# A change to a kernel

A Trainium2 kernel in Tile. Each change is traced through the code before it is run; then its result is given, and at the end why.

## The inputs

From the reference program:

~~~python
D_MODEL = 1024
BATCH = 1
SEQ = 2048
DEPTH = 1
GRID_W = 64
CTX_LEN = 256
D_HYENA = 512
D_GLA = D_MODEL - D_HYENA
GLA_HEADS = 4
GLA_DK = D_GLA // 2
GLA_DV = D_GLA
GLA_HEAD_DK = GLA_DK // GLA_HEADS
GLA_HEAD_DV = GLA_DV // GLA_HEADS
GATE_RANK = 16
GATE_NORMALIZER = 16.0
GLA_CHUNK = 64
SHORT_CONV = 3
FILTER_EMB = 33
FILTER_BANDS = (FILTER_EMB - 1) // 2
FILTER_HIDDEN = 64
FAST_DECAY_PCT = 0.3
SLOW_DECAY_PCT = 1.5
DECAY_TARGET = 1e-2
D_FF = 4 * D_MODEL
EPS = 1e-6
PROJ_WIDTHS = (3 * D_HYENA, GLA_DK, GLA_DK, GLA_DV, GLA_DV, GATE_RANK, GATE_RANK)
PROJ_SPLITS = tuple(int(s) for s in np.cumsum(PROJ_WIDTHS)[:-1])
N_IN = sum(PROJ_WIDTHS)
kernel_name = 'hybrid_hyena_gla_prefix_dit'
_drawn_inputs = setup_inputs
def setup_inputs(seed: int = 0) -> dict:
    key = jax.random.key(seed)
    ks = jax.random.split(key, 29)
    D = D_MODEL
    L = DEPTH
    def nrm(i, shape, scale):
        return scale * jax.random.normal(ks[i], shape, jnp.float32)
    return {
        'x': nrm(0, (BATCH, SEQ, D), 1.0),
        'c': nrm(1, (BATCH, D), 1.0),
        'ctx': nrm(2, (BATCH, CTX_LEN, D), 1.0),
        'c_ctx': nrm(3, (D,), 1.0),
        'w_ada': nrm(4, (L, D, 6 * D), 0.5 * D ** -0.5),
        'b_ada': nrm(5, (L, 6 * D), 0.02),
        'norm_mix': 1.0 + nrm(6, (L, D), 0.05),
        'norm_mlp': 1.0 + nrm(7, (L, D), 0.05),
        'w_in': nrm(8, (L, D, N_IN), D ** -0.5),
        'conv_w': nrm(9, (L, SHORT_CONV, 3 * D_HYENA), SHORT_CONV ** -0.5),
        'conv_b': nrm(10, (L, 3 * D_HYENA), 0.02),
        'filt_w1': nrm(11, (L, FILTER_EMB, FILTER_HIDDEN), FILTER_EMB ** -0.5),
        'filt_b1': nrm(12, (L, FILTER_HIDDEN), 0.1),
        'filt_w2': nrm(13, (L, FILTER_HIDDEN, FILTER_HIDDEN), FILTER_HIDDEN ** -0.5),
        'filt_b2': nrm(14, (L, FILTER_HIDDEN), 0.1),
        'filt_w3': nrm(15, (L, FILTER_HIDDEN, FILTER_HIDDEN), FILTER_HIDDEN ** -0.5),
        'filt_b3': nrm(16, (L, FILTER_HIDDEN), 0.1),
        'filt_freq': 1.0 + nrm(17, (L, FILTER_HIDDEN), 0.1),
        'filt_wout': nrm(18, (L, FILTER_HIDDEN, 2 * D_HYENA), FILTER_HIDDEN ** -0.5),
        'hyena_bias': nrm(19, (L, D_HYENA), 0.5),
        'gk_w_fwd': nrm(20, (L, GATE_RANK, GLA_DK), GATE_RANK ** -0.5),
        'gk_b_fwd': nrm(21, (L, GLA_DK), 0.1),
        'gk_w_bwd': nrm(22, (L, GATE_RANK, GLA_DK), GATE_RANK ** -0.5),
        'gk_b_bwd': nrm(23, (L, GLA_DK), 0.1),
        'gla_norm': 1.0 + nrm(24, (L, GLA_HEAD_DV), 0.05),
        'w_out': nrm(25, (L, D, D), D ** -0.5),
        'w_mlp1': nrm(26, (L, D, D_FF), D ** -0.5),
        'w_mlp2': nrm(27, (L, D_FF, D), D_FF ** -0.5),
        'norm_final': 1.0 + nrm(28, (D,), 0.05),
    }
def setup_inputs(seed=0):
    import zlib
    import numpy as np
    out = dict(_drawn_inputs(seed))
    spreads = {}
    factors = {'ctx': 6.812,
     'c_ctx': 8.0,
     'conv_b': 3.144,
     'gk_w_fwd': 3.499,
     'gk_b_fwd': 8.0,
     'gk_w_bwd': 3.904,
     'gk_b_bwd': 8.0,
     'gla_norm': 8.0,
     'norm_mlp': 3.457}
    for name, (base, spread) in spreads.items():
        noise = np.random.default_rng([zlib.crc32(name.encode()), seed]).standard_normal(out[name].shape)
        drawn = base * np.exp(spread * noise) if base else spread * noise
        out[name] = __import__('jax').numpy.asarray(drawn.astype(out[name].dtype))
    for name, factor in factors.items():
        out[name] = (out[name] * factor).astype(out[name].dtype)
    return out
~~~

## The kernel

This version passes the check below. Parts that the changes do not touch are left out, as marked.

~~~python
import math
from contextlib import ExitStack
from itertools import islice
import numpy as np
import concourse.bass as bass
from concourse import mybir
from concourse._compat import with_exitstack
F32 = mybir.dt.float32
F32R = mybir.dt.float32r
I32 = mybir.dt.int32
AF = mybir.ActivationFunctionType
ALU = mybir.AluOpType
PSUM = bass.MemoryType.PSUM
DRAM = bass.MemoryType.DRAM
P = 128
D = 1024
T = 2048
TC = 256
KD = D // P
DH = 512
NH = 4
FF = 4096
L = 4096
# ... lines 24 to 29 left out
def constants():
    f4 = np.float32
    c = {}
    c["ident"] = np.eye(P, dtype=f4)
    t = np.linspace(0.0, 1.0, T, dtype=f4)
    w = (f4(2.0 * math.pi) * np.arange(T, dtype=f4) / f4(T)).astype(f4)
    fr = np.linspace(1e-4, 15, 16, dtype=f4)
    ang = (w[:, None] * fr[None, :]).astype(f4)
    z = np.concatenate([t[:, None], np.cos(ang), -np.sin(ang)], axis=1).astype(f4)
    m = np.minimum(T - np.arange(T), T - 1)
    c["zt"] = np.ascontiguousarray(np.concatenate([z.T, z[m].T], axis=0))
# ... lines 41 to 44 left out
    tk = np.concatenate([t[32 * j + r], t[np.minimum(T - (32 * j + r), T - 1)]], axis=0)
# ... lines 46 to 51 left out
    kr = np.stack([np.arange(32), np.where(np.arange(32) == 0, 32, np.arange(32) + 32)], axis=1).reshape(64)
# ... lines 53 to 55 left out
    c["dft_k"] = ka.reshape(128, 128).astype(f4)
# ... lines 57 to 59 left out
    c["dft_u"] = ua.reshape(128, 256).astype(f4)
# ... lines 61 to 63 left out
    for k in range(1, 32):
        th = 2 * np.pi * np.outer(n2, k + 64 * np.arange(64)) / L
        co, si = np.cos(th), np.sin(th)
# ... lines 67 to 70 left out
        ib[k, :64, :64] = co.T
        ib[k, 64:, :64] = -si.T
        ib[k, :64, 64:] = si.T
        ib[k, 64:, 64:] = co.T
    for i in range(63):
        h = 0 if i < 31 else 64
        f = 64 * (i + 1) if i < 31 else 32 + 64 * (i - 31)
        th = 2 * np.pi * n2 * f / L
        fb[0, h:h + 64, i] = np.cos(th)
        fb[0, h:h + 64, 64 + i] = -np.sin(th)
        ib[0, i, h:h + 64] = 2 * np.cos(th)
        ib[0, 64 + i, h:h + 64] = -2 * np.sin(th)
# ... lines 83 to 95 left out
    c["dft_y"] = ia.reshape(128, 64).astype(f4)
    mf = np.ones((P, 512), f4)
    mf[:, 0::64] = 0.0
    c["reset"] = mf
    s = (np.arange(P) % 64)[:, None, None]
    q = np.arange(64)[None, None, :]
    af = np.broadcast_to((s <= q), (P, 8, 64)).reshape(P, 512)
    ab = np.broadcast_to((s >= q), (P, 8, 64)).reshape(P, 512)
    c["attm"] = np.ascontiguousarray(np.stack([af, ab], axis=1).astype(np.int32))
    return c
SILC, B_ADA, NMIX, NMLP, CONVW, CONVB, HB, GKB, FLT, TKC, IDC, NPRM = (
    0, 16, 64, 72, 80, 116, 128, 132, 136, 140, 172, 300)
def layout(x):
# ... lines 109 to 113 left out
    col = lambda v: v.reshape(-1, P).T
    prm = np.zeros((P, NPRM), f4)
    for at, v in ((SILC, x["c"]), (SILC + 8, x["c_ctx"]), (B_ADA, x["b_ada"]), (NMIX, x["norm_mix"]),
# ... lines 117 to 119 left out
        prm[:, at:at + v.shape[1]] = v
    for i, nm in enumerate(("filt_b1", "filt_b2", "filt_b3", "filt_freq")):
        prm[:64, FLT + i] = prm[64:, FLT + i] = x[nm][0]
    prm[:, TKC:TKC + 32] = c["tk"]
    prm[:, IDC:IDC + P] = c["ident"]
    o["prm"] = prm
    fpk = np.zeros((P, 1536), f4)
    for i, nm in enumerate(("filt_w1", "filt_w2", "filt_w3")):
        w = x[nm][0]
        n = w.shape[0]
        fpk[0:n, i * P:i * P + 64] = w
        fpk[n:2 * n, i * P + 64:(i + 1) * P] = w
    fpk[:64, 384:896] = x["filt_wout"][0][:, :DH]
    fpk[64:, 384:896] = x["filt_wout"][0][:, DH:]
    fpk[:, 896:1024] = c["dft_k"]
    fpk[:, 1024:1536] = c["negdelta"]
    o["fpk"] = fpk
    gw = np.zeros((P, 2, 256), f4)
    for i in range(4):
        gw[32 * i:32 * i + 16, 0] = x["gk_w_fwd"][0]
        gw[32 * i + 16:32 * i + 32, 1] = x["gk_w_bwd"][0]
    o["gw"] = gw
    blk = lambda w: np.ascontiguousarray(w.reshape(-1, P, w.shape[1]).transpose(1, 0, 2))
    wa = x["w_ada"][0]
    o["wada1"] = np.stack([blk(wa[:, i * 256:(i + 1) * 256]) for i in range(8)])
    o["wada2"] = np.stack([blk(wa[:, 2 * D + i * P:2 * D + (i + 1) * P]) for i in range(32)])
    wi = x["w_in"][0]
    o["wi_vg"] = np.stack([blk(wi[:, 2048 + i * 264:2048 + (i + 1) * 264]) for i in range(4)])
    two = lambda a, b: np.concatenate([blk(wi[:, a:a + P]), blk(wi[:, b:b + P])], axis=2)
# ... lines 149 to 158 stand in the diff
W = dict(filt=14.0, n0=0.74, ms=4, m0=0.3, mpe=5, ma=1.6, mb=0.1, ctx=70.0, kern=80.0, c_norm=0.5, c_gap=5.0,
         c_proj=2.7, c_gate=1.0, k_gen=1.0, k_turn=0.86, k_gap=1.51, conv=80.0, u=1.0, k=1.0, y=1.0, att=127.0,
         start=0.03, pd=0.9, scan=1.5, wts=3.4, outs=3.18, back=0.78, sq=2, wo=5.53, end=8.98, warm=14)
def staged(n, *stages, w=1.0):
    m = len(stages)
    for t in range(n + m - 1):
        for k in range(m):
            if stages[k] and 0 <= t - k < n:
                stages[k](t - k)
        yield w
def run(*streams):
    live = [[e[0], e[1], e[2] if len(e) > 2 else 0.0] for e in streams]
    while live:
        s = min(live, key=lambda e: e[2])
        try:
            s[2] += next(s[0]) / s[1]
        except StopIteration:
            live.remove(s)
@with_exitstack
def hybrid_block(ctx: ExitStack, tc, a, out, dbg=None):
    nc = tc.nc
    dma = nc.sync.dma_start
    mm = nc.tensor.matmul
    tr = nc.tensor.transpose
    act = nc.scalar.activation
    dve = nc.vector
    gps = nc.gpsimd
    def probe(name, ap):
        if dbg is not None and name in dbg:
            dma(dbg[name], ap)
    def mm3(ps, lh, ll, rh, rl, first, last):
        mm(ps, lh, rh, start=first, stop=False)
        mm(ps, lh, rl, start=False, stop=False)
        mm(ps, ll, rh, start=False, stop=last)
    def split(hi, lo, src):
        nc.scalar.copy(hi, src)
        dve.tensor_sub(lo, src, hi.bitcast(F32))
    dr = ctx.enter_context(tc.tile_pool(name="dram", bufs=1, space=DRAM))
    d_s = dr.tile([32, 128, DH], F32, name="d_s")
    d_s0 = dr.tile([1, DH], F32, name="d_s0")
    d_q = dr.tile([2, 256, T], F32, name="d_q")
    d_ki = dr.tile([2, 256, T], F32, name="d_ki")
    d_kt = dr.tile([NH, P, 16, 2, 64], F32, name="d_kt")
    d_dec = dr.tile([2, 256, 32], F32, name="d_dec")
    d_v = dr.tile([T, 512], F32, name="d_v")
    d_og = dr.tile([T, 512], F32, name="d_og")
    d_u = dr.tile([DH, T], F32, name="d_u")
# ... lines 206 to 212 stand in the diff
    def sb(name, side="left", stack=ctx):
        return stack.enter_context(tc.tile_pool(name=name, bufs=1, side=side, reuse_waits="tile"))
    cp = sb("const")
    prm = cp.tile([P, NPRM], F32, name="prm")
    dma(prm[:], a["prm"])
    ident = prm[:, IDC:IDC + P]
    mhalf = cp.tile([P, 8], F32, name="mhalf")
    gps.memset(mhalf[:], -0.5)
    ones = cp.tile([P, P], F32, name="ones")
    gps.memset(ones[:], 1.0)
    sil = cp.tile([P, 16], F32, name="sil")
    mod = cp.tile([P, 16, 2], F32, name="mod")
    scl = cp.tile([P, 2, 8], F32, name="scl")
    mod2 = cp.tile([P, 32], F32, name="mod2")
    scl2 = cp.tile([P, 8], F32, name="scl2")
    normc = cp.tile([P, 4], F32, name="normc")
    s0 = cp.tile([P, NH, P], F32, name="s0")
    ua = cp.tile([P, 256], F32, name="ua")
    iy = cp.tile([P, 64], F32, name="iy")
    def rstd_of(pool, ss, n, scale, tag):
        v = pool.tile([P, n], F32, tag=tag, bufs=4, name=tag)
        gps.tensor_scalar(v[:], ss, scale, EPS, op0=ALU.mult, op1=ALU.add)
        gps.tensor_tensor(v[:], v[:], mhalf[:, 0:n], op=ALU.pow)
        return v
    e1 = ctx.enter_context(ExitStack())
    wp = sb("wp", stack=e1)
    sp = sb("sp", stack=e1)
    hpa = sb("hta", stack=e1)
    def ht_block(pool):
        return [pool.tile([P, KD, 512], F32R, tag=t, bufs=1, name=t) for t in ("hth", "htl")]
    def load_w(src):
        n = src.shape[-1]
        hi = wp.tile([P, KD, 264], F32R, tag="whi", bufs=2, name="whi")
        lo = wp.tile([P, KD, 264], F32R, tag="wlo", bufs=2, name="wlo")
        for h in range(2):
            raw = wp.tile([P, 4, 264], F32, tag="raw", bufs=1, name="raw")
            ks = slice(4 * h, 4 * h + 4)
            dma(raw[:, :, 0:n], src[:, ks, :])
            split(hi[:, ks, 0:n], lo[:, ks, 0:n], raw[:, :, 0:n])
        return hi, lo
    gw = wp.tile([P, 2, 256], F32, name="gw")
    def gate_chain(pool, d, j, z, n, mask):
# ... lines 255 to 257 left out
        act(t1[:, 0:n], z, AF.Abs, bias=b)
        act(t1[:, 0:n], t1[:, 0:n], AF.Exp, scale=-1.0)
        act(t1[:, 0:n], t1[:, 0:n], AF.Ln, bias=1.0)
        dve.tensor_scalar(lg[:, 0:n], z, b, 0.0, op0=ALU.add, op1=ALU.min)
        gps.tensor_sub(lg[:, 0:n], lg[:, 0:n], t1[:, 0:n])
        st = 1 if d == 0 else -1
        dve.tensor_tensor_scan(t1[:, 0:n][:, ::st], mask, lg[:, 0:n][:, ::st], 0.0, op0=ALU.mult, op1=ALU.add)
# ... lines 265 to 267 left out
    def norm_in(src, nt, junk):
        xs = []
        for i in range(nt):
            xt = sp.tile([P, D], F32, tag="xt", bufs=4, name="xt")
            dma(xt[:], src[i * P:(i + 1) * P, :])
            ss = sp.tile([P, 1], F32, tag="ss", bufs=4, name="ss")
            act(junk, xt[:], AF.Square, accum_out=ss[:])
            rs = rstd_of(sp, ss[:], 1, 1.0 / D, "rs")
            dve.tensor_scalar(xt[:], xt[:], rs[:], None, op0=ALU.mult)
            xs.append(xt)
        return xs
    def norm_out(xs, hi, lo, s):
        n = len(xs) * P
        for k in range(KD):
            pp = pt("xp")
            for i, xt in enumerate(xs):
                tr(pp[:, i * P:(i + 1) * P], xt[:, k * P:(k + 1) * P], ident)
            tt = sp.tile([P, 512], F32, tag="tt", bufs=2, name="tt")
            act(tt[:, 0:n], pp[:, 0:n], AF.Identity, bias=mod[:, k, s:s + 1], scale=scl[:, s, k:k + 1])
            dve.tensor_copy(hi[:, k, 0:n], tt[:, 0:n])
            dve.tensor_sub(lo[:, k, 0:n], tt[:, 0:n], hi[:, k, 0:n].bitcast(F32))
            yield W["c_norm"]
    def flat(t):
        return t[:].rearrange("p k n -> p (k n)")[:, 0:D]
    act(sil[:], prm[:, SILC:SILC + 16], AF.Silu)
    with ExitStack() as ek:
        xp = sb("xp", stack=ek)
        kp = sb("kp", side="right", stack=ek)
        g = kp.tile([P, T], F32, name="g")
        fpk = kp.tile([P, 1536], F32, name="fpk")
        dma(fpk[:, 0:384], a["fpk"][:, 0:384])
        wo, ka, nd = fpk[:, 384:896], fpk[:, 896:1024], fpk[:, 1024:1536]
        sqa = kp.tile([P, 512], F32, name="sqa")
        def kt_(tag, name):
            return kp.tile([P, DH], F32, tag=tag, bufs=2, name=name)
        zrow = kp.tile([1, 256], F32, name="zrow")
        gps.memset(zrow[:], 0.0)
        fb = kp.tile([P, 4], F32, name="fb")
        dve.tensor_scalar(fb[:, 3:4], prm[:, FLT + 3:FLT + 4], 1.0 / TWO_PI, None, op0=ALU.mult)
        dve.tensor_scalar(fb[:, 0:3], prm[:, FLT:FLT + 3], fb[:, 3:4], None, op0=ALU.mult)
        first_in, fs = {}, {}
        warm = pt("warm")
        for i in range(W["warm"]):
            mm(warm[:, 0:P], ones[:], ones[:], start=True, stop=True)
        def load_zt():
            zt = kp.tile([66, T], F32, tag="za0", bufs=1, name="zt")
            for i in range(4):
                sl = slice(i * 512, (i + 1) * 512)
                dma(zt[:, sl], a["zt"][:, sl])
                first_in[i] = zt[:, sl]
        def f1(t):
            l, i = divmod(t, 4)
            pp = pt("pf")
            mm(pp[:], fpk[0:66 if l == 0 else P, l * P:(l + 1) * P], first_in[i], start=True, stop=True)
            ar = kt_(("ka", "kb")[t % 2], "ar")
            act(ar[:], pp[:], AF.Identity, bias=fb[:, l:l + 1], scale=fb[:, 3:4])
            fs[t] = ar
        def f2(t):
            ar = fs[t]
            nn = kt_(("kc", "kd")[t % 2], "nn")
            dve.tensor_scalar(nn[:], ar[:], MAGIC, None, op0=ALU.add)
            dve.scalar_tensor_tensor(nn[:], nn[:], -MAGIC, ar[:], op0=ALU.add, op1=ALU.subtract)
            fs[t] = nn
        def f3(t):
            l, i = divmod(t, 4)
            nn = fs.pop(t)
            first_in[i] = nn[:] if l < 2 else g[:, i * 512:(i + 1) * 512]
            act(first_in[i], nn[:], AF.Sin, scale=-2.0 * PI_LO)
        pmt = pt("pmt")
        def load_ada(j, tag):
            wt = wp.tile([P, KD, 264], F32R, tag=tag, bufs=2, name="wada")
            wf = wt[:].rearrange("p k n -> p (k n)").bitcast(F32)[:, 0:2048].rearrange("p (k n) -> p k n", k=KD)
# ... lines 340 to 342 left out
        def mod_pe(js):
            for j in js:
                wf = load_ada(j, "whi")
                pm = pt("pm")
                for k in range(KD):
                    mm(pm[0:2, 0:256], sil[:, k::8], wf[:, k, :], start=(k == 0), stop=(k == 7))
                    if k == 3:
                        yield 1.7
                mr = kp.tile([2, 256], F32, tag="mr", bufs=2, name="mr")
                nc.scalar.copy(mr[:], pm[0:2, 0:256])
                yield 1.7
                for m in range(2):
                    tr(pmt[:, 4 * j + 2 * m:4 * j + 2 * m + 2], mr[:, m * P:(m + 1) * P], ident[0:2, 0:2])
        def mod_dve(js):
            for j in js:
                wf = load_ada(j, "wlo")
                for s in range(2):
                    ac = xp.tile([P, TC], F32, tag="ke", bufs=2, name="ac")[:]
                    for k in range(KD):
                        sc = sil[:, 8 * s + k:8 * s + k + 1]
                        if k == 0:
                            dve.tensor_scalar(ac, wf[:, k, :], sc, None, op0=ALU.mult)
                        else:
                            dve.scalar_tensor_tensor(ac, wf[:, k, :], sc, ac, op0=ALU.mult, op1=ALU.add)
                        yield 0.33
                    for m in range(2):
                        o = 4 * j + 2 * m + s
                        mm(pmt[:, o:o + 1], ac[:, m * P:(m + 1) * P], ones[:, 0:1], start=True, stop=True)
# ... lines 371 to 389 left out
        def context_steps():
# ... lines 391 to 404 left out
            for g_, c0, n in ((3, 232, 32), (0, 0, 264), (1, 0, 264)):
                hi, lo = load_w(a["wi_vg"][g_][:, :, c0:c0 + n])
                for i in range(2):
                    pp = pt("pc")
                    for k in range(KD):
                        ts = slice(i * P, (i + 1) * P)
# ... lines 411 to 428 left out
            for j in range(2):
                hi, lo = load_w(a["wi_qk"][j][:, :, P:2 * P])
# ... lines 431 to 437 left out
            def c1(t):
# ... lines 439 to 470 left out
        def kernel_steps():
            for hc in range(2):
# ... lines 473 to 475 left out
                def gen(t):
# ... lines 477 to 479 left out
                    for s in range(2):
                        ss = slice(s * 256, (s + 1) * 256)
# ... lines 482 to 494 left out
                def first(t):
                    kn = st.pop(t)
                    p2 = pt("pk")
                    for i in range(2):
                        for s in range(2):
                            mm(p2[:, (2 * i + s) * P:(2 * i + s + 1) * P],
                               kn[:, s * 256 + i * P:s * 256 + (i + 1) * P], ka, start=True, stop=True)
                    for i in range(2):
                        z4 = zk[i][:].rearrange("p w (a r) -> p w a r", r=32)
                        (nc.scalar.copy if i else dve.tensor_copy)(
                            z4[:, :, :, 2 * t:2 * t + 2],
                            p2[:, i * 256:(i + 1) * 256].rearrange("p (s a w) -> p w a s", s=2, a=2))
# ... lines 507 to 538 left out
                def second(t):
                    zt, dff = st.pop(t)
                    kk = 2 * t
                    pu = pt("pu")
                    for s in range(2):
                        q = (kk + s) % 4
                        mm(pu[:, s * 256:(s + 1) * 256], dff[:, q * P:(q + 1) * P], zt[:, s * 256:(s + 1) * 256],
                           start=True, stop=True)
                    ks = kt_("kb", "ks")
                    nc.scalar.copy(ks[:], pu[:])
                    k3 = ks[:].rearrange("p (k c) -> p k c", k=2)
                    if t == 0:
                        dma(d_s0[:, cs], k3[127:128, 0, :])
                        dma(d_s[0, 127:128, cs], zrow[0:1, :])
                        dma(d_s[0, 0:127, cs], k3[0:127, 0, :])
                        dma(d_s[1, :, cs], k3[:, 1, :])
                    else:
                        dma(d_s[kk:kk + 2, :, cs].rearrange("k p c -> p k c"), k3)
# ... lines 557 to 573 left out
    def token_major(grp, w, tbs):
        c0 = 264 * grp
        hi, lo = w
# ... lines 577 to 579 left out
        for tb in tbs:
            if grp == 3:
                gs = ap.tile([P, 4, 32], F32, tag="gs", bufs=2, name="gs")
            for i in range(4):
                pp = pt("pv")
                ts = slice(i * P, (i + 1) * P)
# ... lines 586 to 605 left out
    def mod_block(j):
        ac = ap.tile([P, P], F32, tag="mac", bufs=2, name="mac")
# ... lines 608 to 623 left out
    def gates(tbs):
        log_tables()
        steps = [(j, tb) for j in range(2) for tb in tbs]
        ws, es = {}, {}
        def chain(t):
            j, tb = steps[t]
# ... lines 630 to 649 left out
        def main(t):
            j, tb = steps[t]
# ... lines 652 to 664 left out
        def turn(t):
            j, tb = steps[t]
# ... lines 667 to 686 left out
    def hyena_in(i, tbs):
        xvh, xvl = load_w(a["wi_xv"][i])
        x0h, x0l = load_w(a["wi_x0"][i])
        for tb in tbs:
            cv = []
            for h_, l_, c0, ct in ((xvh, xvl, 0, 4 + i), (xvh, xvl, P, 8 + i), (x0h, x0l, 0, i)):
                ps = pt("ph")
# ... lines 694 to 714 left out
    def load_u(ct):
        uc = pre.tile([P, T], F32, tag="uc", bufs=2, name="uc")
        dma(uc[:], d_u[ct * P:(ct + 1) * P, :])
        return uc
# ... lines 719 to 721 left out
    for half in range(2):
        t0, t1 = tbs = (2 * half, 2 * half + 1)
# ... lines 724 to 755 left out
    def conv_steps():
        for hc in range(2):
            cs = slice(hc * 256, (hc + 1) * 256)
            za, st = [], {}
            for i in range(2):
                if hc:
                    ucs[i] = load_u(2 + i)
                za.append(fp.tile([P, 64, 64], F32, tag="za", bufs=2, name="za"))
# ... lines 764 to 783 left out
            def k0(t):
# ... lines 785 to 791 left out
                for h in range(2):
                    hs = slice(h * 64, (h + 1) * 64)
# ... lines 794 to 808 left out
            def k2(t):
# ... lines 810 to 853 left out
            def y2(t):
# ... lines 855 to 859 left out
                p4 = st["p4"]
# ... lines 861 to 872 left out
    def load_wo(k):
        raw = rawp.tile([P, D], F32, tag="raw", bufs=2, name="raw")
        dma(raw[:], a["w_out"][k * P:(k + 1) * P, :])
        h_ = wop.tile([P, D], F32R, name=f"woh{k}")
        l_ = wop.tile([P, D], F32R, name=f"wol{k}")
        split(h_[:], l_[:], raw[:])
        woh.append(h_)
        wol.append(l_)
    ys = {}
    def load_y(t, a_):
# ... lines 883 to 886 left out
        split(yh[:], yl[:], yt[:])
        ys[t, a_] = (yh, yl)
    def proj_half(t, a_):
        yh, yl = ys.pop((t, a_))
        for h in range(2):
# ... lines 892 to 894 left out
            for k in range(4):
                sl = slice(h * 512, (h + 1) * 512)
                mm3(pp[:], yh[:, k, :], yl[:, k, :], woh[4 * a_ + k][:, sl], wol[4 * a_ + k][:, sl],
# ... lines 898 to 901 left out
    for i in range(2):
        for d in range(2):
            gps.memset(az[i][d][:], 0.0)
    def load_q(h):
        hr = slice(h * 64, (h + 1) * 64)
        dc = gp.tile([P, 32], F32, tag="dc", bufs=2, name="dc")
        qi = gp.tile([P, T], F32, tag="qi", bufs=2, name="qi")
        ki = gp.tile([P, T], F32, tag="ki", bufs=1, name="ki")
        for d in range(2):
            ds_ = slice(d * 64, (d + 1) * 64)
            dma(dc[ds_, :], d_dec[d, hr, :])
            dma(qi[ds_, :], d_q[d, hr, :])
            dma(ki[ds_, :], d_ki[d, hr, :])
        heads[h, "q"] = (qi, ki, dc)
    def states(h):
        kt, vv = heads[h, "kv"]
        qi, ki, dc = heads[h, "q"]
        ss = gp.tile([P, 32, P], F32, tag="ss", bufs=2, name="ss")
        gps.tensor_copy(ss[0:64, 0, :], s0[0:64, h, :])
        gps.tensor_copy(ss[64:128, 31, :], s0[64:128, h, :])
        for n8 in range(4):
            pps = [pt("pd"), pt("pd")]
            for i in range(4):
                b = n8 * 4 + i
                for c_ in range(2):
                    mm(pps[c_][:, i * P:(i + 1) * P], kt[c_ * 64:(c_ + 1) * 64, b].rearrange("p d n -> p (d n)"),
                       vv[c_ * 64:(c_ + 1) * 64, b, :], start=True, stop=True)
            for c_ in range(2):
# ... lines 930 to 932 left out
                nc.scalar.copy(ss[0:64, n + 1:n + 2 * m:2, :], p3[0:64, 0:m, :])
                m = 1 if n == 0 else 0
                nc.scalar.copy(ss[64:128, n - 1 + 2 * m:n + 6:2, :], p3[64:128, m:4, :])
                yield W["pd"]
        heads[h] = (vv, qi, ki, ss)
        for n in range(31):
            dve.scalar_tensor_tensor(ss[0:64, n + 1, :], ss[0:64, n, :], dc[0:64, n:n + 1], ss[0:64, n + 1, :],
                                     op0=ALU.mult, op1=ALU.add)
            m = 31 - n
            dve.scalar_tensor_tensor(ss[64:128, m - 1, :], ss[64:128, m, :], dc[64:128, m:m + 1],
                                     ss[64:128, m - 1, :], op0=ALU.mult, op1=ALU.add)
            if n % 4 == 3:
                yield W["scan"]
    def weights(h, b8):
        vv, qi, ki, ss = heads[h]
        pa = [pt("pa"), pt("pa")]
        for b in range(8):
            for c_ in range(2):
                t0 = (b8 * 8 + b) * P + c_ * 64
                for d in range(2):
                    mm(pa[d][c_ * 64:(c_ + 1) * 64, b * 64:(b + 1) * 64],
                       ki[d * 64:(d + 1) * 64, t0:t0 + 64], qi[d * 64:(d + 1) * 64, t0:t0 + 64],
# ... lines 955 to 957 left out
        at = gp.tile([P, 512], F32, tag="at", bufs=2, name="at")
        gps.tensor_add(at[:], az[b8][0][:], az[b8][1][:])
        heads[h, b8] = at
    def outputs(h, q):
        vv, qi, ki, ss = heads[h]
        at = heads[h, q // 2]
# ... lines 964 to 969 left out
        for i in range(4):
            for c_ in range(2):
                ar = at[c_ * 64:(c_ + 1) * 64, ((q % 2) * 4 + i) * 64:((q % 2) * 4 + i + 1) * 64]
                mm(o_(i, c_), ar, vv[c_ * 64:(c_ + 1) * 64, b0 + i, :], start=(i == 0), stop=False)
        for i in range(4):
            b = b0 + i
            for c_ in range(2):
                mm(o_(i, c_), qi[:, b * P + c_ * 64:b * P + (c_ + 1) * 64], ss[:, 2 * b + c_, :],
                   start=False, stop=(i == 3))
        oq = gp.tile([P, 512], F32, tag="oq", bufs=2, name="oq")
        act(oq[:], po[:], AF.Square)
        ms = gp.tile([P, 4], F32, tag="ms", bufs=2, name="ms")
        dve.tensor_reduce(ms[:], oq[:].rearrange("p (b e) -> p b e", b=4), axis=mybir.AxisListType.X, op=ALU.add)
        rs = rstd_of(gp, ms[:], 4, 1.0 / P, "grs")
        for i in range(4):
            dve.scalar_tensor_tensor(oq[:, i * P:(i + 1) * P], po[:, i * P:(i + 1) * P], rs[:, i:i + 1],
                                     og[:, i, :], op0=ALU.mult, op1=ALU.mult)
        heads[h, "o", q] = oq
    def back(h, q):
        oq = heads.pop((h, "o", q))
        pp = pt("pp")
        for i in range(4):
            tr(pp[:, i * P:(i + 1) * P], oq[:, i * P:(i + 1) * P], ident)
        yg = gp.tile([P, 512], F32, tag="yg", bufs=2, name="yg")
        nc.scalar.copy(yg[:], pp[:])
        dma(d_yt[DH + h * P:DH + (h + 1) * P, q * 512:(q + 1) * 512], yg[:])
    def attention_steps(hs):
        last = (hs[0] - 1, 3) if hs[0] else None
        if not last:
            yield from states(0)
            for q in range(2):
                weights(0, q)
                yield W["wts"]
        for h in hs:
            for q in range(4):
                if q == W["sq"] and h + 1 < NH:
                    yield from states(h + 1)
                outputs(h, q)
                yield W["outs"]
                if last:
                    back(*last)
                    yield W["back"]
                last = (h, q)
# ... lines 1013 to 1015 left out
                if q >= 2 and h + 1 < NH:
                    weights(h + 1, q - 2)
                    yield W["wts"]
    load_q(0)
    run((conv_steps(), W["conv"]), (attention_steps((0, 1, 2)), W["att"], W["start"]))
    ef.close()
    wop = sb("wop", side="right", stack=ew)
    yop = sb("yop", side="right", stack=ew)
    with ExitStack() as er:
        rawp = sb("rawp", side="right", stack=er)
        def load_wos():
            for k in range(KD):
                load_wo(k)
                yield 1.0
        run((load_wos(), W["wo"]), (attention_steps((3,)), W["end"]))
    for t in range(2):
        load_y(t, 0)
        proj_half(t, 0)
        if t == 0:
            back(3, 3)
# ... lines 1036 to 1126 stand in the diff
            if t > 1:
                load_y(t, 0)
            load_y(t, 1)
            xt = op.tile([P, D], F32, tag="xt", bufs=2, name="xt")
            dma(xt[:], a["x"][t0:t0 + P, :])
            if t > 1:
                proj_half(t, 0)
# ... lines 1134 to 1140 stand in the diff
            gps.tensor_add(x1[:], x1[:], xt[:])
            dma(d_x1[t0:t0 + P, :], x1[:])
            ss = op.tile([P, 1], F32, tag="ss", bufs=2, name="ss")
            act(xt[:], x1[:], AF.Square, accum_out=ss[:])
            rs = rstd_of(op, ss[:], 1, 1.0 / D, "ors")
            dve.tensor_scalar(x1[:], x1[:], rs[:], None, op0=ALU.mult)
            xs[t] = x1
        pend = []
        def h2_step(n=1):
# ... lines 1150 to 1216 stand in the diff
    from concourse.bass_utils import run_bass_kernel_spmd as _run
    nc = _bacc.Bacc("TRN2", target_bir_lowering=False, num_devices=1)
    arrays, args = {}, {}
    for name, v in layout(inputs).items():
        arrays[f"in_{name}_dram"] = v
        args[name] = nc.dram_tensor(f"in_{name}_dram", v.shape, mybir.dt.from_np(v.dtype), kind="ExternalInput").ap()
    o = nc.dram_tensor("out_0_dram", (1, T, D), F32, kind="ExternalOutput").ap()
    with _tile.TileContext(nc) as tc:
        hybrid_block(tc, args, o[0])
    r = _run(nc, [arrays], core_ids=[0])
    return r.results[0]["out_0_dram"]
~~~

## The check

Each version is built for the chip and then run in the instruction-level simulator with its race detector on. The run must end, and the outputs must be finite and agree with the reference within bounds. A version can fail by a data race, a semaphore race, a deadlock, NaN or inf, wrong values, a read of memory that it has not written, or a refusal by the build. The simulator fills memory that was never written with NaN and refuses most reads of bytes that still belong to an earlier tile. Tile gives a tile its slot at its first write; tiles of one tag take their slots in the order in which the code first writes them, while other ready work may be reordered; a deadlock over slots is found when the kernel is built.

## Change 1, to the kernel above

~~~diff
--- before.py
+++ after.py
@@ -149,10 +149,10 @@
     o["wi_qk"] = np.stack([two(1536 + i * P, 1792 + i * P) for i in range(2)])
     o["wi_xv"] = np.stack([two(512 + i * P, 1024 + i * P) for i in range(4)])
     o["wi_x0"] = np.stack([blk(wi[:, i * P:(i + 1) * P]) for i in range(4)])
-    o["w1"] = np.stack([blk(x["w_mlp1"][0][:, i * P:(i + 1) * P]) for i in range(32)])
-    w2 = x["w_mlp2"][0]
-    o["w2"] = np.stack([np.stack([blk(w2[f * 512:(f + 1) * 512, i * 256:(i + 1) * 256]) for i in range(4)])
-                        for f in range(8)])
+    w1 = x["w_mlp1"][0].reshape(2, 4, P, 16, 2, P)
+    o["w1"] = np.stack([np.stack([w1[l, :, :, n, i].transpose(1, 0, 2).reshape(P, 512)
+                                  for i, l in ((0, 0), (0, 1), (1, 1), (1, 0))], axis=1) for n in range(16)])
+    o["w2"] = x["w_mlp2"][0].reshape(32, P, D)
     for n in ("zt", "dft_u", "dft_f", "dft_i", "dft_y", "reset", "attm"):
         o[n] = c[n]
     return {k: np.ascontiguousarray(v) for k, v in o.items()}
@@ -206,7 +206,8 @@
     d_x0 = dr.tile([DH, T], F32, name="d_x0")
     d_yt = dr.tile([D, T], F32, name="d_yt")
     d_x1 = dr.tile([T, D], F32, name="d_x1")
-    d_h2 = dr.tile([D, T], F32, name="d_h2")
+    d_h2 = dr.tile([2, 4, P, 4, 512], F32, name="d_h2")
+    d_m = dr.tile([32, P, T], F32, name="d_m")
     psp = ctx.enter_context(tc.tile_pool(name="psp", bufs=8, space=PSUM))
     def pt(name="ps"):
         return psp.tile([P, 512], F32, tag="ps", bufs=8, name=name)
@@ -1036,91 +1037,58 @@
     probe("yt", d_yt[:])
     eg.close()
     em = ctx.enter_context(ExitStack())
-    hp = sb("hp", stack=em)
-    mqs = [sb("mqa", stack=em)]
-    chunks = [0]
-    def load_m(src):
-        n = chunks[0]
-        chunks[0] += 1
-        mq, b = (mqs[0], 1) if n % 4 == 0 else (mqs[1], 3)
-        raw = mq.tile([P, 1024], F32, tag="raw", bufs=b, name="raw")
-        hi = mq.tile([P, 1024], F32R, tag="whi", bufs=b, name="whi")
-        lo = mq.tile([P, 1024], F32R, tag="wlo", bufs=b, name="wlo")
-        dma(raw[:], src)
-        split(hi[:], lo[:], raw[:])
+    wm = sb("wm", stack=em)
+    rp = [sb("rp0", stack=em)]
+    bp = [sb("bp0", stack=em)]
+    nraw = [0]
+    bops = {}
+    def raw_tile():
+        pool = rp[nraw[0] % len(rp)]
+        nraw[0] += 1
+        return pool.tile([P, 7, 512], F32, tag="raw", bufs=1, name="raw")
+    PR = {1: (0, 0), 2: (1, 1), 3: (6, 2), 4: (2, 6), 5: (4, 4), 6: (5, 5), 7: (3, 3)}
+    ORDER = (1, 2, 6, 5, 7, 4, 3)
+    def fill_raw(tb, kp, eng):
+        r = raw_tile()
+        dma(r[:, 0:4, :], d_h2[tb, kp])
+        eng.tensor_sub(r[:, 4, :], r[:, 3, :], r[:, 0, :])
+        eng.tensor_sub(r[:, 5, :], r[:, 2, :], r[:, 4, :])
+        eng.tensor_sub(r[:, 6, :], r[:, 1, :], r[:, 5, :])
+        eng.tensor_sub(r[:, 3, :], r[:, 2, :], r[:, 3, :])
+        return r
+    def fill_split(kp, r):
+        pool = bp[0] if kp == 0 else bp[1]
+        hi = pool.tile([P, 7, 512], F32R, tag=f"bh{kp}", bufs=1, name="bh")
+        lo = pool.tile([P, 7, 512], F32R, tag=f"bl{kp}", bufs=1, name="bl")
+        for m in ORDER:
+            j = PR[m][1]
+            split(hi[:, j, :], lo[:, j, :], r[:, j, :])
+        bops[kp] = (hi, lo)
+    def w_raw(n):
+        r = raw_tile()
+        dma(r[:, 0:4, :], a["w1"][n])
+        gps.tensor_tensor(r[:, 4, :], r[:, 3, :], r[:, 2, :], op=ALU.add)
+        gps.tensor_sub(r[:, 5, :], r[:, 4, :], r[:, 0, :])
+        gps.tensor_sub(r[:, 3, :], r[:, 0, :], r[:, 3, :])
+        gps.tensor_sub(r[:, 6, :], r[:, 1, :], r[:, 5, :])
+        return r
+    def w_split(r, m):
+        j = PR[m][0]
+        hi = wm.tile([P, 512], F32R, tag=f"wh{j}", bufs=1, name="wh")
+        lo = wm.tile([P, 512], F32R, tag=f"wl{j}", bufs=1, name="wl")
+        split(hi[:], lo[:], r[:, j, :])
         return hi, lo
-    hh = [[hp.tile([P, 1024], F32R, tag=t, bufs=8, name=t) for t in ("h2h", "h2l")] for k in range(KD)]
-    def big(name):
-        return mf.tile([P, D], F32, tag="t4", bufs=3, name=name)
-    def final_steps(tb, acc, i):
-        t0 = tb * 1024 + i * P
-        x2, sq = ((hp.tile([P, D], F32R, tag=t, bufs=8, name="x2")[:].bitcast(F32) for t in ("h2h", "h2l")) if tb
-                  else (big("x2")[:], big("sq")[:]))
-        dma(x2, d_x1[t0:t0 + P, :])
-        yield 0.0
-        ss = mf.tile([P, 4], F32, tag="ss", bufs=2, name="ss")
-        for h in range(2):
-            hs = slice(h * 512, (h + 1) * 512)
-            pp = pt()
-            for k in range(4):
-                tr(pp[:, k * P:(k + 1) * P], acc[:, h * 4 + k, i * P:(i + 1) * P], ident)
-            dve.tensor_add(x2[:, hs], x2[:, hs], pp[:])
-            act(sq[:, hs], x2[:, hs], AF.Square, accum_out=ss[:, h:h + 1])
-            yield 1.0
-        gps.tensor_add(ss[:, 2:3], ss[:, 0:1], ss[:, 1:2])
-        rs = rstd_of(mf, ss[:, 2:3], 1, 1.0 / D, "mrs")
-        dve.scalar_tensor_tensor(x2, x2, rs[:], nf[:], op0=ALU.mult, op1=ALU.mult)
-        dma(out[t0:t0 + P, :], x2)
-    def final(tb, acc, i):
-        run((final_steps(tb, acc, i), 1.0))
-    def load_h(tb):
-        for k in range(KD):
-            hr = big("hr")
-            dma(hr[:], d_h2[k * P:(k + 1) * P, tb * 1024:(tb + 1) * 1024])
-            hh[k] = [hp.tile([P, 1024], F32R, tag=t, bufs=8, name=t) for t in ("h2h", "h2l")]
-            split(hh[k][0][:], hh[k][1][:], hr[:])
-    uu = []
-    def first(f, w, after):
-        wh, wl = (t[:].rearrange("p (k n) -> p k n", k=KD) for t in w)
-        h_ = mp.tile([P, 1024], F32R, tag="uh", bufs=4, name="uh")
-        l_ = mp.tile([P, 1024], F32R, tag="ul", bufs=4, name="ul")
-        for th in range(2):
-            sl = slice(th * 512, (th + 1) * 512)
-            pp = pt()
-            for k in range(KD):
-                mm3(pp[:], wh[:, k, :], wl[:, k, :], hh[k][0][:, sl], hh[k][1][:, sl], k == 0, k == KD - 1)
-            rr = mp.tile([P, 512], F32, tag="rr", bufs=2, name="rr")
-            act(rr[:], pp[:], AF.Relu)
-            act(rr[:], rr[:], AF.Square)
-            dve.tensor_copy(h_[:, sl], rr[:])
-            dve.tensor_sub(l_[:, sl], rr[:], h_[:, sl].bitcast(F32))
-            after(2 * f + th)
-        uu.append((h_, l_))
-    def second(acc, fg, k, w, dd, sl):
-        wh, wl = (t[:].rearrange("p (k n) -> p k n", k=4) for t in w)
-        n = sl.stop - sl.start
-        pp = pt()
-        fs = slice(dd * P, (dd + 1) * P)
-        for f in range(4):
-            mm3(pp[:, 0:n], wh[:, f, fs], wl[:, f, fs], uu[f][0][:, sl], uu[f][1][:, sl], f == 0, f == 3)
-        g2 = mod2[:, 24 + k:25 + k]
-        if fg == 0:
-            dve.tensor_scalar(acc[:, k, sl], pp[:, 0:n], g2, None, op0=ALU.mult)
-        else:
-            dve.scalar_tensor_tensor(acc[:, k, sl], pp[:, 0:n], g2, acc[:, k, sl], op0=ALU.mult, op1=ALU.add)
-    def w1_chunk(n):
-        return load_m(a["w1"][n].rearrange("p k n -> p (k n)"))
     with ExitStack() as eo:
         op = sb("op", stack=eo)
         g1b = op.tile([P, D], F32, name="g1b")
-        def gate_rows():
+        def gate_rows(dst, pool, c0):
             for h in range(2):
                 pp = pt()
                 for k in range(4):
-                    dg = op.tile([P, 256], F32, tag="tt", bufs=4, name="dg")[:, 0:P]
-                    dve.tensor_scalar(dg, ident, mod2[:, 4 * h + k:4 * h + k + 1], None, op0=ALU.mult)
+                    dg = pool.tile([P, 512], F32, tag="tt", bufs=2, name="dg")[:, 0:P]
+                    dve.tensor_scalar(dg, ident, mod2[:, c0 + 4 * h + k:c0 + 4 * h + k + 1], None, op0=ALU.mult)
                     mm(pp[:, k * P:(k + 1) * P], ones[:], dg, start=True, stop=True)
-                dve.tensor_copy(g1b[:, h * 512:(h + 1) * 512], pp[:])
+                dve.tensor_copy(dst[:, h * 512:(h + 1) * 512], pp[:])
         xs = {}
         def proj(t):
             t0 = t * P
@@ -1134,7 +1102,7 @@
             h2_step()
             proj_half(t, 1)
             if t == 0:
-                gate_rows()
+                gate_rows(g1b, op, 0)
             x1 = op.tile([P, D], F32, tag="x1", bufs=5, name="x1")
             for h in range(2):
                 dve.tensor_mul(x1[:, h * 512:(h + 1) * 512], ys.pop((t, "p", h))[:], g1b[:, h * 512:(h + 1) * 512])
@@ -1150,67 +1118,215 @@
             while n and pend:
                 h2_out(*pend.pop(0))
                 n -= 1
-        def h2_out(t, k2):
-            ts = slice((t - 1) * P, (t + 1) * P)
+        def h2_out(t, kp):
+            tb, p = divmod(t // 2, 4)
             pp = pt()
-            for k in (2 * k2, 2 * k2 + 1):
-                o = (k % 2) * 256
-                for i in range(2):
-                    tr(pp[:, o + i * P:o + (i + 1) * P], xs[t - 1 + i][:, k * P:(k + 1) * P], ident)
-                tt = op.tile([P, 256], F32, tag="tt", bufs=4, name="tt")
-                act(tt[:], pp[:, o:o + 256], AF.Identity, bias=mod2[:, 8 + k:9 + k], scale=scl2[:, k:k + 1])
-                if t < 8:
-                    dve.tensor_copy(hh[k][0][:, ts], tt[:])
-                    dve.tensor_sub(hh[k][1][:, ts], tt[:], hh[k][0][:, ts].bitcast(F32))
-                else:
-                    dma(d_h2[k * P:(k + 1) * P, ts], tt[:])
+            for o, (i, k) in enumerate(((0, kp), (0, kp + 4), (1, kp + 4), (1, kp))):
+                tr(pp[:, o * P:(o + 1) * P], xs[t - 1 + i][:, k * P:(k + 1) * P], ident)
+            tt = op.tile([P, 512], F32, tag="tt", bufs=2, name="tt")
+            p4, t4 = (v[:].rearrange("p (o c) -> p o c", o=4) for v in (pp, tt))
+            for k, sl in ((kp, slice(0, 4, 3)), (kp + 4, slice(1, 3))):
+                act(t4[:, sl], p4[:, sl], AF.Identity, bias=mod2[:, 8 + k:9 + k], scale=scl2[:, k:k + 1])
+            dma(d_h2[tb, kp][:, :, p * P:(p + 1) * P], t4)
         for t in range(16):
             proj(t)
             if t > 1 and t % 2 == 0:
-                pend.extend((t - 1, k2) for k2 in range(4))
+                pend.extend((t - 1, kp) for kp in range(4))
             h2_step()
-        first_w = w1_chunk(0)
+            if t == 13:
+                fill_split(0, fill_raw(0, 0, dve))
+                r0 = w_raw(0)
+                wops = {m: w_split(r0, m) for m in ORDER}
+                raw1 = fill_raw(0, 1, dve)
         ew.close()
-        mqs.append(sb("mqb", side="right", stack=em))
-        mp = sb("mp", side="right", stack=em)
-        first(0, first_w, lambda i: (pend.extend((15, k2) for k2 in range(4 - 4 * i)), h2_step(1)))
+        bp.append(sb("bp1", side="right", stack=em))
+        pend.extend((15, kp) for kp in range(4))
         h2_step(9)
     probe("x1", d_x1[:])
-    mf = sb("mf", stack=em)
+    rp.append(sb("rp1", stack=em))
+    us = sb("us", stack=em)
+    def prod(ps, w, m, kp, start, stop):
+        hi, lo = w[m]
+        bh, bl = bops[kp]
+        j = PR[m][1]
+        sl = slice(kp * P, (kp + 1) * P)
+        for i, (x_, y_) in enumerate(((hi, bh), (hi, bl), (lo, bh))):
+            mm(ps[:], x_[:, sl], y_[:, j, :], start=start and i == 0, stop=stop and i == 2, skip_group_check=True)
+    def full(ps, w, m, start):
+        for kp in range(4):
+            prod(ps, w, m, kp, start and kp == 0, kp == 3)
+    def keep(ps, tag):
+        t = us.tile([P, 512], F32, tag=tag, bufs=2, name=tag)
+        nc.scalar.copy(t[:], ps[:])
+        return t
+    def put(n, tb, i, j, src, add=None):
+        c = us.tile([P, 512], F32, tag="c", bufs=6, name="c")
+        if add is None:
+            act(c[:], src[:], AF.Relu)
+        else:
+            dve.tensor_add(c[:], src[:], add[:])
+            act(c[:], c[:], AF.Relu)
+        act(c[:], c[:], AF.Square)
+        dma(d_m[2 * n + i, :, tb * 1024 + j * 512:tb * 1024 + (j + 1) * 512], c[:])
+    def unit_first(w, n, tb):
+        ps = {m: pt() for m in ORDER}
+        for kp in range(4):
+            if kp:
+                if kp == 1:
+                    fill_split(1, raws.pop(0))
+                else:
+                    fill_split(kp, fill_raw(tb, kp, gps))
+            for m in ORDER:
+                prod(ps[m], w, m, kp, kp == 0, kp == 3)
+        p1 = keep(ps[1], "p1")
+        put(n, tb, 0, 0, ps[2], p1)
+        u2 = us.tile([P, 512], F32, tag="u2", bufs=2, name="u2")
+        dve.tensor_add(u2[:], ps[6][:], p1[:])
+        u3 = us.tile([P, 512], F32, tag="u3", bufs=2, name="u3")
+        dve.tensor_add(u3[:], ps[7][:], u2[:])
+        put(n, tb, 1, 1, ps[5], u3)
+        put(n, tb, 1, 0, ps[4], u3)
+        p5 = keep(ps[5], "p1")
+        dve.tensor_add(u2[:], ps[3][:], u2[:])
+        put(n, tb, 0, 1, u2, p5)
+    raws = [raw1]
+    rw = {}
+    for tb in range(2):
+        late = None
+        for n in range(16):
+            last = n == 15
+            if n == 0:
+                if tb:
+                    fill_split(0, raws.pop(0))
+                    raws.append(fill_raw(tb, 1, gps))
+                unit_first(wops, n, tb)
+                rw[1] = w_raw(1)
+                wops = {m: w_split(rw[1], m) for m in ORDER}
+                continue
+            w, nxt = wops, {}
+            x, y = pt(), pt()
+            if n < 15:
+                rw[n + 1] = w_raw(n + 1)
+            elif tb == 0:
+                rw[16] = w_raw(0)
+            r, rn = rw[n], rw[n + 1] if n < 15 or tb == 0 else None
+            full(x, w, 1, True)
+            p1 = keep(x, "p1")
+            if rn is not None:
+                nxt[1] = w_split(rn, 1)
+            if late:
+                late[0]()
+            if n > 1:
+                w[4] = w_split(r, 4)
+            z = pt()
+            full(z, w, 2, True)
+            put(n, tb, 0, 0, z, p1)
+            if rn is not None:
+                nxt[2] = w_split(rn, 2)
+            if late:
+                late[1]()
+            if n > 1:
+                w[3] = w_split(r, 3)
+            full(x, w, 6, False)
+            u2 = keep(x, "u2")
+            if rn is not None:
+                nxt[6] = w_split(rn, 6)
+            full(y, w, 5, True)
+            if rn is not None:
+                nxt[5] = w_split(rn, 5)
+            full(x, w, 7, False)
+            u3 = keep(x, "u3")
+            put(n, tb, 1, 1, y, u3)
+            if rn is not None:
+                nxt[7] = w_split(rn, 7)
+            def late4(n=n, x=x, w=w, tb=tb):
+                full(x, w, 4, False)
+                put(n, tb, 1, 0, x)
+            def late3(n=n, y=y, w=w, u2=u2, tb=tb):
+                full(y, w, 3, False)
+                put(n, tb, 0, 1, y, u2)
+            late = (late4, late3)
+            wops = nxt
+        late[0]()
+        late[1]()
+        if tb == 0:
+            wops[4], wops[3] = w_split(rw[16], 4), w_split(rw[16], 3)
+            raws.append(fill_raw(1, 0, gps))
+    em.close()
+    mf = sb("mf")
+    acc = mf.tile([P, 16, D], F32, name="acc")
     nf = mf.tile([P, D], F32, name="nf")
+    g2b = mf.tile([P, D], F32, name="g2b")
+    w2s, us_ = {}, {}
+    def load_w2(g, kb):
+        raw = mf.tile([P, D], F32, tag="raw", bufs=2, name="raw")
+        dma(raw[:], a["w2"][4 * g + kb])
+        hi = mf.tile([P, D], F32R, tag=f"w2h{kb}", bufs=2, name="w2h")
+        lo = mf.tile([P, D], F32R, tag=f"w2l{kb}", bufs=2, name="w2l")
+        split(hi[:], lo[:], raw[:])
+        w2s[g, kb] = (hi, lo)
+    def load_u(g, b):
+        raw = mf.tile([P, 4, 512], F32, tag="ur", bufs=2, name="ur")
+        dma(raw[:], d_m[4 * g:4 * g + 4, :, b * 512:(b + 1) * 512].rearrange("k p t -> p k t"))
+        us_[g, b] = raw
+    def split_u(g, b, kbs):
+        raw = us_[g, b]
+        if kbs[0] == 0:
+            us_[g, b, "s"] = [mf.tile([P, 4, 512], F32R, tag=t, bufs=2, name=t) for t in ("uh", "ul")]
+        hi, lo = us_[g, b, "s"]
+        for kb in kbs:
+            split(hi[:, kb, :], lo[:, kb, :], raw[:, kb, :])
+    gs = [(g, b) for g in range(8) for b in range(4)]
+    for kb in range(4):
+        load_w2(0, kb)
+        if kb == 0:
+            load_u(0, 0)
+        split_u(0, 0, (kb,))
+    load_u(0, 1)
     dma(nf[:], a["norm_final"].partition_broadcast(P))
-    done = None
-    for tb in range(2):
-        for fg in range(8):
-            if tb + fg:
-                uu.clear()
-            for f in range(len(uu), 4):
-                first(f, w1_chunk(4 * fg + f), lambda i: final(0, done, i) if tb and fg == 0 else None)
-            if fg == 7 and tb == 0:
-                load_h(1)
-            if fg == 0:
-                acc = mf.tile([P, KD, 1024], F32, tag="acc", bufs=1, name="acc")
-            w2 = lambda d2: load_m(a["w2"][fg, d2].rearrange("p k n -> p (k n)"))
-            if tb == 1 and fg == 7:
-                ws = [w2(d2) for d2 in range(4)]
-                ends = [final_steps(tb, acc, i) for i in range(8)]
-                for g in ends:
-                    next(g)
-                for c0, c1 in ((0, 512), (512, 768), (768, 1024)):
-                    tiles = ends[c0 // P:c1 // P]
-                    for k in range(KD):
-                        second(acc, fg, k, ws[k // 2], k % 2, slice(c0, c1))
-                        if k == 5 and c1 == 1024:
-                            for g in tiles:
-                                next(g)
-                    run(*((g, 1.0) for g in tiles))
-            else:
-                for d2 in range(4):
-                    w = w2(d2)
-                    for dd in range(2):
-                        for c0, c1 in ((0, 512), (512, 1024)):
-                            second(acc, fg, 2 * d2 + dd, w, dd, slice(c0, c1))
-        done = acc
+    gate_rows(g2b, mf, 24)
+    for at, (g, b) in enumerate(gs):
+        if at + 2 < len(gs):
+            load_u(*gs[at + 2])
+        uh, ul = us_.pop((g, b, "s"))
+        us_.pop((g, b))
+        for p in range(4):
+            if at + 1 < len(gs):
+                split_u(*gs[at + 1], (p,))
+            if p == 1 and g < 7:
+                load_w2(g + 1, b)
+            tb, j = divmod(b, 2)
+            tile = tb * 8 + 2 * p + j
+            ts = slice(p * P, (p + 1) * P)
+            if g >= 6:
+                x2 = mf.tile([P, D], F32, tag="x2", bufs=2, name="x2")
+                if g == 6:
+                    dma(x2[:], d_x1[tile * P:(tile + 1) * P, :])
+            if g == 7:
+                ss = mf.tile([P, 4], F32, tag="ss", bufs=2, name="ss")
+            for h in range(2):
+                hs = slice(h * 512, (h + 1) * 512)
+                pp = pt()
+                for kb in range(4):
+                    wh, wl = w2s[g, kb]
+                    mm3(pp[:], uh[:, kb, ts], ul[:, kb, ts], wh[:, hs], wl[:, hs], kb == 0, kb == 3)
+                ac = acc[:, tile, hs]
+                if g == 0:
+                    dve.tensor_copy(ac, pp[:])
+                elif g < 7:
+                    dve.tensor_add(ac, ac, pp[:])
+                else:
+                    dve.tensor_mul(x2[:, hs], pp[:], g2b[:, hs])
+                    (dve if at == 31 and p == 3 else gps).tensor_add(x2[:, hs], x2[:, hs], ac)
+                    act(ac, x2[:, hs], AF.Square, accum_out=ss[:, h:h + 1])
+            if g == 6:
+                dve.tensor_mul(acc[:, tile, :], acc[:, tile, :], g2b[:])
+                gps.tensor_add(acc[:, tile, :], acc[:, tile, :], x2[:])
+            elif g == 7:
+                gps.tensor_add(ss[:, 2:3], ss[:, 0:1], ss[:, 1:2])
+                rs = rstd_of(mf, ss[:, 2:3], 1, 1.0 / D, "mrs")
+                dve.scalar_tensor_tensor(x2[:], x2[:], rs[:], nf[:], op0=ALU.mult, op1=ALU.mult)
+                dma(out[tile * P:(tile + 1) * P, :], x2[:])
 def kernel(**inputs):
     import concourse.bacc as _bacc
     import concourse.tile as _tile
~~~

### Trace

1. Hunks in order. Layout: `w1` becomes (16, P, 4, 512) and `w2` becomes (32, P, D). DRAM: `d_h2` becomes [2,4,P,4,512] and `d_m` [32,P,T] is new. The MLP pools `hp`, `mqa`, `mqb`, `mp` and old `mf` go. `wm`, `rp0`, `bp0`, `bp1`, `rp1`, `us` and a new `mf` come, with seven-product helpers. `gate_rows` gains a destination, a pool and a column. `h2_out` packs four transposes into one bank. The first MLP matmul runs in `unit_first` and an interleaved loop over x, y, z banks. The second runs after `em.close()`, with `acc` [P,16,D] and the final norm fused in.

2. Are the seven products algebraically right? The weight stack order `((0, 0), (0, 1), (1, 1), (1, 0))` gives slots A11, A12, A22, A21. `w_raw` makes slot4 = A21+A22 = S1, slot5 = S1-A11 = S2, slot3 = A11-A21 = S3, slot6 = A12-S2 = S4. Slot 3 is overwritten only after slot 4 has read it. `h2_out` stores B11, B21, B22, B12. `fill_raw` makes slot4 = B12-B11 = T1, slot5 = B22-T1 = T2, slot6 = B21-T2 = -T4, slot3 = B22-B12 = T3. `PR` then pairs A11·B11, A12·B21, S4·B22, A22·(-T4), S1·T1, S2·T2, S3·T3. These are the Winograd products, with P4 negated so that it is added.

3. Are the sums right? In the loop, x holds P1, then P1+P6 (`u2`), then +P7 (`u3`), and `late4` adds the negated P4 for C21. y holds P5. y+u3 is C22, and `late3` adds P3 and then u2 for C12. z+p1 is C11. `unit_first` forms the same four from seven banks. The x bank restarts only with P1's first product, and x, y and z lie in separate banks, so no `first_mm` clears another sum. Resuming with start=False finds the written bits set and adds, as the Trainium skill's PSUM page states. At most 7 or 8 banks are live out of 8.

4. Token order: could columns be permuted? For t=1, `divmod(0, 4)` gives tb 0, p 0. For t=15, `divmod(7, 4)` gives tb 1, p 3. Even tiles are j=0 and odd tiles j=1. `d_m` columns are tb*1024+j*512+p*128, and the reader's `tile = tb * 8 + 2 * p + j` with b = 2tb+j inverts that. Row 2n+i matches `w2` block 4g+kb.

5. Is `d_h2[0, 0]` complete at t=13? The entries (7, kp) are queued at t=8. One pops at t=8, two at t=9 and the last inside `proj(10)`. All of tb 0 is written before `fill_raw(0, 0, dve)`. The tail holds (13,3) plus four (15,kp), which is five entries, and `h2_step(9)` drains them.

6. Can raw slots deadlock? Calls 0, 1, 2 use rp0, each after the previous one has been split. With two pools, call 3 uses rp1 and call 4 rp0. rw[1] is call 5 (rp1), rw[2] call 6 (rp0), rw[15] call 19 (rp1), rw[16] call 20 (rp0), and `fill_raw(1, 0, gps)` call 21 (rp1). From n=3 on, when rw[n+1] is written, the tile displaced is rw[n-1], whose last read is `w_split(r, 3)` in trip n-1. For tb=1 call 22 takes rp0, after rw[16]'s products 4 and 3 have been split. Calls 23 and 24 follow in the same way. No cycle shows.

7. Weight tags have bufs=1. `nxt[1]` is written after `full(x, w, 1, True)`. `w[4]` at n=2 comes after `late[0]()`, the old reader, and `w[3]` after `late[1]()`. At the tb boundary both lates run before `wops[4], wops[3]`. `u2` has two slots, and the older one is read before the third write. These orders hold.

8. Operands: `dve.tensor_add(u2[:], ps[6][:], p1[:])` has one PSUM input, and so do `put` and `tensor_mul(x2, pp, g2b)`. The gpsimd calls touch only SBUF. DRAM round trips through `d_m` and `d_x1` are tracked by tile.

9. Space in the middle phases, per partition. Constants: 1216+32+512+64+128+64+128+32+32+2048+1024+256 = 5536. `wm` 14*2048 = 28672, `rp0` 14336, `bp0` 28672, `bp1` 6*14336 = 86016. With `op` (4096+4096+8192+20480 and scraps) that makes about 200.3 thousand bytes. With `rp1` 14336 and `us` 24576 in place of `op` it makes 202144. The usable amount by the Trainium skill's SBUF page is 224-16 = 208 KiB, or 212992 bytes. Both fit.

10. Does the last phase fit? After `em.close()` the constants and `mf` remain. `acc` is 16*1024*4 = 65536. `nf` and `g2b` are 8192, running to 73728. `raw` with bufs=2 is 8192, to 81920. `w2h0..3` and `w2l0..3` are eight tags with bufs=2 and 4096 each, 65536, to 147456. `ur` is 2*8192 = 16384, to 163840. `uh` and `ul` are 4*8192 = 32768, to 196608. `x2` is 8192, to 204800. The tag `tt` that `gate_rows(g2b, mf, 24)` opens in `mf` is 2*2048 = 4096, to 208896. `ss` 2*32 and `mrs` 4*32 bring it to 209088.

11. Adding the constants of step 9: 209088 + 5536 = 214624 bytes. That is 1632 above 212992. Could a tag be free for sharing? All of them belong to one pool, and without `offset=` slots are shared only within a tag. `tt` is short-lived but keeps its own slots, and `x2` starting only at g=6 does not lend its slots to another tag. Did the removed code need as much? Its last phase took 65536+12288+73728+49152+5536, about 206240 and some scraps, under the limit, so that phase of the passing kernel does not contradict 212992. Any left-out constant tile would only raise the new sum.

12. Weighing. The algebra, token order, slot rotation and bank use all close. The one disagreement is the `mf` pool with the constants, about 1.6 KiB over the usable partition. It would be met at the build, before any instruction is simulated. The remaining doubt is that the page gives the usable size as approximate. The forecast is a refusal for lack of SBUF space.

Verdict before the run: the build refuses it (chance of passing: 27 in 100).

### Result

The version was refused by the build.

~~~text
ValueError: Not enough space for pool "mf" with 204.1875 kb per partition, max_allocated=0 in MemoryType.SB. There was 202.4375 kb per partition left
  Pool allocated at kernel.py:215
  line 1341, in kernel: hybrid_block(tc, args, o[0])
~~~

## Trying a fix

Steps 10 and 11 found this fault: the 209088 bytes of `mf` are the message's 204.1875 kb. Against 202.4375 kb left, the excess is 1.75 kb. A repair must free that much, and `tt` in `mf` holds 2048-byte slots where `gate_rows` uses only 512 bytes.

~~~diff
--- before.py
+++ after.py
@@ -1082,9 +1082,9 @@
         op = sb("op", stack=eo)
         g1b = op.tile([P, D], F32, name="g1b")
-        def gate_rows(dst, pool, c0):
+        def gate_rows(dst, pool, c0, n=512):
             for h in range(2):
                 pp = pt()
                 for k in range(4):
-                    dg = pool.tile([P, 512], F32, tag="tt", bufs=2, name="dg")[:, 0:P]
+                    dg = pool.tile([P, n], F32, tag="tt", bufs=2, name="dg")[:, 0:P]
                     dve.tensor_scalar(dg, ident, mod2[:, c0 + 4 * h + k:c0 + 4 * h + k + 1], None, op0=ALU.mult)
                     mm(pp[:, k * P:(k + 1) * P], ones[:], dg, start=True, stop=True)
@@ -1285,5 +1285,5 @@
     load_u(0, 1)
     dma(nf[:], a["norm_final"].partition_broadcast(P))
-    gate_rows(g2b, mf, 24)
+    gate_rows(g2b, mf, 24, P)
     for at, (g, b) in enumerate(gs):
         if at + 2 < len(gs):
~~~

The two `tt` slots of `mf` shrink from 4096 to 1024 bytes, so the pool needs 206016 bytes, or 201.1875 kb, with 1.25 kb to spare. The call for `op` keeps its width, and the slot count and every access stay the same. The risk is a fault that the refusal hid: the resumed sums of the seven products, a slot cycle, or their rounding. The trace's orders and pairings, recounted, hold, so a pass is likelier. Chance of passing: 80 in 100.

The patched version passed the check.

The run confirms that 3072 bytes fewer in `mf` are enough and that the refusal hid no second fault that this check finds; the patched version was not run on a chip. The patch cures the fault for the check. It gives up nothing of the change, since `tt` keeps two slots and `op` its width. Passing a tag in, so that the scratch borrows the `x2` slots before g=6, would be another place to mend.

## Why change 1 failed

The deciding rule comes from the language: without `offset=`, slots are shared only within a tag, and each tag keeps its own for the pool's whole life. A short-lived scratch that a helper opens under a tag of its own therefore counts in full in whatever pool it is handed. Before the change `gate_rows` took no pool and drew its scratch from `op`, which was closed before the old `mf` was opened, so the last phase never carried that tag.

On a chip. The build refuses this version, so no program exists and nothing reaches a chip.

The trace in hindsight. Steps 10 and 11 decided it, and their sum for `mf` holds. Step 11 put the overrun at 1632 bytes; the message gives 1792. The 160 bytes between likely come from constants or reservations not among the printed tiles, which step 11 allowed for when it said that a left-out constant tile would only raise the sum. The doubt in step 12 about the approximate usable size is settled: what the message reports left, plus the 5536 constant bytes, is 212832, within 160 of 212992. The patched version keeps the product algebra, raw-tile rotation and banks of steps 2, 3, 6 and 7, so their closures agree with its pass. Step 9 found that the middle phases fit, and no earlier pool was refused.

To carry over. When a rewrite gives a phase a new pool close to the partition limit, add up every tag in bytes times its bufs, including the scratch tags that a shared helper opens in whatever pool it is handed, and compare the sum with what the pools still open leave of the partition.
